# A change to a kernel

A Trainium2 kernel in raw Bass. Each change is traced through the code before it is run; then its result is given, and at the end why.

## The inputs

From the reference program:

~~~python
D_MODEL = 1024
BATCH = 1
SEQ = 1024
DEPTH = 1
N_META = 16
LEAD = 128
N_PAD = LEAD - N_META
BLOCK = 128
HG_HEADS = 8
HG_DK = 128
HG_DV = 128
HG_WIDTH = HG_HEADS * HG_DK
HG_CHUNK = 16
MLA_HEADS = 16
MLA_NOPE = 128
MLA_ROPE = 64
MLA_V = 128
MLA_Q_RANK = 384
MLA_KV_RANK = 256
MLA_SCALE = (MLA_NOPE + MLA_ROPE) ** -0.5
ROPE_BASE = 10000.0
PEER_HEADS = 8
PEER_NKEYS = 128
PEER_N = PEER_NKEYS * PEER_NKEYS
PEER_HALF = 128
PEER_QDIM = 2 * PEER_HALF
PEER_TOPK = 16
ALPHA = (2 * DEPTH) ** 0.25
BETA = (8 * DEPTH) ** -0.25
EPS = 1e-5
IN_SIZES = (HG_WIDTH, HG_WIDTH, HG_WIDTH, HG_WIDTH, MLA_Q_RANK, MLA_KV_RANK, MLA_ROPE, D_MODEL, D_MODEL)
IN_WIDTH = 4 * HG_WIDTH + MLA_Q_RANK + MLA_KV_RANK + MLA_ROPE + 2 * D_MODEL
kernel_name = 'hybrid_hgrn2_mla_peer_block'
_drawn_inputs = setup_inputs
def setup_inputs(seed: int = 0) -> dict:
    key = jax.random.key(seed)
    ks = jax.random.split(key, 20)
    nrm = jax.random.normal
    f32 = jnp.float32
    L = DEPTH
    return {
        'x': nrm(ks[0], (BATCH, SEQ, D_MODEL), f32),
        'meta_tokens': nrm(ks[1], (N_META, D_MODEL), f32),
        'hgrn_lb_logits': 0.1 * nrm(ks[2], (DEPTH + 1, HG_WIDTH), f32),
        'w_in': nrm(ks[3], (L, D_MODEL, IN_WIDTH), f32) * D_MODEL ** -0.5,
        'q_norm_gain': 1.0 + 0.01 * nrm(ks[4], (L, MLA_Q_RANK), f32),
        'kv_norm_gain': 1.0 + 0.01 * nrm(ks[5], (L, MLA_KV_RANK), f32),
        'w_uq': nrm(ks[6], (L, MLA_Q_RANK, MLA_HEADS * (MLA_NOPE + MLA_ROPE)), f32) * MLA_Q_RANK ** -0.5,
        'w_ukv': nrm(ks[7], (L, MLA_KV_RANK, MLA_HEADS * (MLA_NOPE + MLA_V)), f32) * MLA_KV_RANK ** -0.5,
        'hgrn_norm_gain': 1.0 + 0.01 * nrm(ks[8], (L, HG_WIDTH), f32),
        'w_proj_hgrn': nrm(ks[9], (L, HG_WIDTH, D_MODEL), f32) * HG_WIDTH ** -0.5,
        'w_proj_mla': nrm(ks[10], (L, MLA_HEADS * MLA_V, D_MODEL), f32) * (MLA_HEADS * MLA_V) ** -0.5,
        'w_out': nrm(ks[11], (L, D_MODEL, D_MODEL), f32) * (BETA * D_MODEL ** -0.5),
        'ln1_gain': 1.0 + 0.01 * nrm(ks[12], (L, D_MODEL), f32),
        'ln1_bias': 0.01 * nrm(ks[13], (L, D_MODEL), f32),
        'peer_query': nrm(ks[14], (L, D_MODEL, PEER_HEADS * PEER_QDIM), f32) * D_MODEL ** -0.5,
        'peer_sub_keys': nrm(ks[15], (L, PEER_HEADS, 2, PEER_NKEYS, PEER_HALF), f32) * PEER_HALF ** -0.5,
        'peer_u': nrm(ks[16], (L, PEER_N, D_MODEL), f32) * D_MODEL ** -0.5,
        'peer_v': nrm(ks[17], (L, PEER_N, D_MODEL), f32) * BETA,
        'ln2_gain': 1.0 + 0.01 * nrm(ks[18], (L, D_MODEL), f32),
        'ln2_bias': 0.01 * nrm(ks[19], (L, D_MODEL), f32),
    }
def setup_inputs(seed=0):
    import zlib
    import numpy as np
    out = dict(_drawn_inputs(seed))
    spreads = {}
    factors = {'q_norm_gain': 8.0,
     'kv_norm_gain': 8.0,
     'hgrn_norm_gain': 20.788,
     'ln2_gain': 33.629,
     'ln2_bias': 33.009}
    for name, (base, spread) in spreads.items():
        noise = np.random.default_rng([zlib.crc32(name.encode()), seed]).standard_normal(out[name].shape)
        drawn = base * np.exp(spread * noise) if base else spread * noise
        out[name] = jnp.asarray(drawn.astype(out[name].dtype))
    for name, factor in factors.items():
        out[name] = (out[name] * factor).astype(out[name].dtype)
    return out
~~~

## The kernel

This version passes the check below. Parts that the changes do not touch are left out, as marked.

~~~python
from contextlib import ExitStack
import numpy as np
import concourse.bass as bass
from concourse import mybir
F32 = mybir.dt.float32
U32 = mybir.dt.uint32
U8 = mybir.dt.uint8
ALU = mybir.AluOpType
ACT = mybir.ActivationFunctionType
AX = mybir.AxisListType.X
P = 128
D = 1024
KD = D // P
SEQ = 1024
META = 16
HALF = 256
NH = SEQ // HALF
NB = HALF // P
NBLK = SEQ // P
KEYS = META + SEQ
CHUNK = 16
PAIR = 2 * CHUNK
NPAIR = HALF // PAIR
HG = 8
MH = 16
QT, KVT = 3, 2
ROPE = 64
SCALE = float((128 + ROPE) ** -0.5)
PH = 8
TOP = 16
NSEL = PH * TOP
ALPHA = float(2 ** 0.25)
EPS = 1e-5
NEG = -1e30
DVC = 10 + NB
STEPS = 4
ROUNDS = NSEL // STEPS
GSLOT = STEPS * NB
GELU_A, GELU_B = 0.044715, 0.7978845608028654
C_ID, C_ONE, C_MA, C_NS, C_END = 0, P, 2 * P, 2 * P + HALF, 2 * P + 2 * HALF
C_CAUS = C_END + HALF
C_IOTA = C_CAUS + P
C_COS = C_IOTA + 32
C_SIN = C_COS + KEYS
C_W = C_SIN + KEYS
ARENA_W = 42400
def constants():
# ... lines 48 to 52 left out
    tl = t % P
    c[:, C_MA:C_MA + HALF] = (s[:, None] <= tl) & (s[:, None] // CHUNK == tl // CHUNK)
    c[:, C_NS:C_NS + HALF] = t % CHUNK != 0
    c[:, C_END:C_END + HALF] = t % CHUNK == CHUNK - 1
    c[:, C_CAUS:C_CAUS + P] = np.where(s[None, :] <= s[:, None], 0.0, NEG)
    c[:, C_IOTA:C_IOTA + 32] = np.arange(32) % 16
    inv = (np.float32(10000.0) ** (-np.arange(32, dtype=np.float32) / np.float32(32))).astype(np.float32)
    ang = np.arange(KEYS, dtype=np.float32)[None, :] * inv[:, None]
    c[:, C_COS:C_COS + KEYS] = np.tile(np.cos(ang), (4, 1))
    c[:, C_SIN:C_SIN + KEYS] = np.concatenate([-np.sin(ang), np.sin(ang)] * 2)
    cross = (s[:, None] // PAIR == tl // PAIR) & (s[:, None] // CHUNK % 2 == 0) & (tl // CHUNK % 2 == 1)
    return c, cross.astype(np.float32)
def build_program(nc, a):
    with ExitStack() as ctx:
        def sb(name, shape, dt=F32, where=ctx):
            return where.enter_context(nc.sbuf_tensor(name, shape, dt))
# ... lines 69 to 76 left out
        sem = {n: ctx.enter_context(nc.semaphore("s_" + n)) for n in names}
        got = [ctx.enter_context(nc.semaphore(f"s_got{i}")) for i in range(GSLOT)]
        stage_done = ctx.enter_context(nc.semaphore("s_stage_done"))
        def end_stage(eng, n):
            eng.drain().then_inc(stage_done, 1)
            eng.wait_ge(stage_done, 5 * n + 5)
        def apart(eng):
            eng.sem_inc(sem["apart"], 1)
        PS = ctx.enter_context(nc.psum_tensor("PS", [P, 8 * 512], F32))
        def bank(i):
            return PS[:, 512 * i:512 * i + HALF]
        def wide(i):
            return PS[:, 512 * i:512 * i + 512]
        C = sb("C", [P, C_W])
        MB = sb("MB", [P, HALF], U8)
        PV = sb("PV", [P, 29])
        small = sb("small", [P, 64])
        fcol = small[:, 56:59]
        LB, OML = small[:, 0:8], small[:, 8:16]
        EPSC = small[:, 16:17]
# ... lines 97 to 99 left out
        EIDX = sb("EIDX", [P, NB, NSEL], U32)
        GATE = sb("GATE", [P, NB, NSEL])
        XM = sb("XM", [P, KD, META])
        ident, ones = C[:, C_ID:C_ID + P], C[:, C_ONE:C_ONE + P]
        ARENA = sb("ARENA", [P, ARENA_W])
        top = [0]
        def at(off):
            top[0] = off
        def new(n):
            v = ARENA[:, top[0]:top[0] + n]
            top[0] += n
            assert top[0] <= ARENA_W
            return v
        def new3(x, y):
            return new(x * y).rearrange("p (x y) -> p x y", x=x)
        def new4(x, y, z):
            return new(x * y * z).rearrange("p (x y z) -> p x y z", x=x, y=y)
        at(0)
        ROW = [new(2 * D) for _ in range(GSLOT)]
        HB, ACC = new3(NB, D), new3(NB, D)
        IDX = [new(NB).bitcast(U32) for _ in range(STEPS)]
        ga_, gx_, gz_, gt_, gu_, gw_ = (new(GSLOT) for _ in range(6))
        st2 = new(16)
        BASE = top[0]
        XT = new3(KD, HALF)
        YH = new3(HG, HALF)
        YM = new3(MH, HALF)
# ... lines 127 to 151 left out
        V = new3(NBLK + 1, 2 * P)
        PR = [new(KEYS) for _ in range(2)]
# ... lines 154 to 156 left out
        MIX = new3(KD, HALF)
# ... lines 158 to 161 left out
        HT = new3(KD, HALF)
        XK = new3(NB, D)
# ... lines 164 to 166 left out
        WO = new3(KD, D)
# ... lines 168 to 188 left out
        def jobs_of(hf):
            nfull = NB * (hf + 1)
            out = [("qrA", None), ("qn", 0), ("qrB", None), ("qn", 1)]
            out += [("kn", (e, c, min(512, META + HALF * (hf + 1) - c)))
                    for c in range(0, META + HALF * (hf + 1), 512) for e in range(2)]
            out += [("v", (j, 2)) for j in range(0, nfull, 2)] + [("v", (nfull, 1))]
            return [(what, arg, 7 - i % 2, i // 2) for i, (what, arg) in enumerate(out)]
        def bank_jobs(hf, b):
            return sum(j[2] == b for j in jobs_of(hf))
        def before(count, hf, u):
            return count(hf) * u + 8 * sum(count(x) for x in range(hf))
        def groups_of(hf):
            out, n = [], 0
            for i in range(2 * NB):
                tiles = list(range(NB * hf + i % NB + 2))
                here = []
                for c in range(0, len(tiles), 4):
                    here.append((tiles[c:c + 4], 3 + n % 2, n // 2))
                    n += 1
                out.append(here)
            return out
        def bank_groups(hf, b):
            return sum(g[1] == b for here in groups_of(hf) for g in here)
        def keys_of(hf, b):
            return META + HALF * hf + P * (b + 1)
        def rows_of(hf, b, tile):
            return P if tile < NB * hf + b + 1 else META
        def cols(b):
            return slice(P * b, P * b + P)
# ... lines 218 to 275 left out
        def _(pe):
            def mm(out, lhsT, rhs, start, stop):
                return pe.matmul(out, lhsT, rhs, start=start, stop=stop, skip_group_check=True)
            def product(out, w, x, n=KD):
                for kt in range(n):
                    last = mm(out, w(kt), x(kt), kt == 0, kt == n - 1)
                return last
# ... lines 283 to 302 left out
            for hf in range(NH):
                def project(g, name):
# ... lines 305 to 310 left out
                    for i in range(NB if name == "I" else 1):
                        for kt in range(KD):
                            if name == "I":
                                last = mm(bank(b)[:, cols(i)], XT[:, kt, cols(i)], w[:, kt, :], kt == 0, kt == KD - 1)
                            else:
                                last = mm(bank(b), w[:, kt, :], XT[:, kt, :], kt == 0, kt == KD - 1)
                            if kt == KD - 1 and i == (NB if name == "I" else 1) - 1:
                                last.then_inc(sem[name], 1)
                            yield
                def all_of(steps):
                    for _ in steps:
                        pass
                def head(g, following):
                    pe.wait_ge(sem["ks32"], g + 1)
                    pe.wait_ge(sem["st"], g * NPAIR)
# ... lines 326 to 343 left out
                    more = iter(())
                    if following:
                        def both():
                            yield from project(g + 1, "F")
                            yield from project(g + 1, "G")
                        more = both()
                    pe.wait_ge(sem["qd32"], g + 1)
                    for p in range(NPAIR):
# ... lines 352 to 356 left out
                        mm(u, ksT[r:r + 32, c:c + P], isb[r:r + 32, c:c + P], True, True).then_inc(sem["St"], 1)
                        next(more, None)
                        next(more, None)
                        if p == 0:
                            pe.wait_ge(sem["S0"], g + 1)
                        else:
                            pe.wait_ge(sem["st"], g * NPAIR + p)
                        mm(bank(6)[:, 32 * p:32 * p + 32], Spp[p % 2], qd32[:, 32 * p:32 * p + 32], False,
                           True).then_inc(sem["inter"], 1)
                    all_of(more)
                    if following:
                        all_of(project(g + 1, "Q"))
                    pe.wait_ge(sem["sq"], g + 1)
                    mm(bank(4), ones, sqh, True, True).then_inc(sem["ms"], 1)
                    if following:
                        all_of(project(g + 1, "I"))
                pe.wait_ge(sem["xt_in"], 16 * hf + 16)
                for name in "FGQI":
                    all_of(project(HG * hf, name))
                with pe.Fori(0, HG - 1) as h:
                    head(h + HG * hf, True)
# ... lines 378 to 399 left out
                def pair(u):
                    G = u + 8 * hf
# ... lines 402 to 423 left out
                    def scores(i):
                        e, b = divmod(i, NB)
                        nk = keys_of(hf, b)
                        pe.wait_ge(sem["exp"], G * 2 * NB + i)
                        for c in range(0, nk, 512):
                            n = min(512, nk - c)
                            mm(PS[:, c:c + n], qn[e][:, cols(b)], kn[e][:, c:c + n], True, False)
                            last = mm(PS[:, c:c + n], qr[ROPE * e:ROPE * e + ROPE, cols(b)],
                                      krT[ROPE * e:ROPE * e + ROPE, c:c + n], False, True)
                        last.then_inc(sem["Sm"], 1)
                    def turn(i, group):
                        tiles, bk, n = group
                        pe.wait_ge(sem[f"pe{bk}"], before(lambda x: bank_groups(x, bk), hf, u) + n)
                        for s, t in enumerate(tiles):
                            r = rows_of(hf, i % NB, t)
                            last = pe.transpose(wide(bk)[0:r, cols(s)], PR[i % 2][:, P * t:P * t + r], ident)
                        last.then_inc(sem[f"pt{bk}"], 1)
                    def values(i, group):
                        e, b = divmod(i, NB)
                        tiles, bk, n = group
                        pe.wait_ge(sem[f"pe{bk}"], before(lambda x: bank_groups(x, bk), hf, u) + (n + 1))
                        for s, t in enumerate(tiles):
                            r = rows_of(hf, b, t)
                            last = mm(bank(5)[:, cols(b)], V[0:r, t, cols(e)], PTs[bk - 3][0:r, cols(s)],
                                      t == 0, r < P)
                        last.then_inc(sem[f"pv{bk}"], 1)
                    def output(i):
                        pe.wait_ge(sem["pn"], G * 2 * NB + (i + 1))
                        if i % NB == 0:
                            pe.wait_ge(sem["OE"], G * 2 + i // NB)
                        for n, group in enumerate(groups[i]):
                            turn(i, group)
                            if n:
                                values(i, groups[i][n - 1])
                        values(i, groups[i][-1])
# ... lines 459 to 466 left out
                with pe.Fori(0, KD) as n:
                    N = n + KD * hf
# ... lines 469 to 487 left out
                with pe.Fori(0, PH) as h:
                    H = h + PH * hf
# ... lines 490 to 496 left out
                        pe.wait_ge(sem["pqe"], H * 2 + (j + 1))
                        pe.wait_ge(sem["pse"], H * 2 + j)
                        for b in range(NB):
                            last = mm(bank(2 + j)[:, cols(b)], qT[j][:, cols(b)], wsk[:, j, :], True, True)
                        last.then_inc(sem["ps"], 1)
                end_stage(pe, 6 * hf + 5)
            end_stage(pe, 6 * NH)
        @block.scalar
        def _(act):
            def run(out, in_, func, done, **kw):
                return act.activation(out, in_, func, **kw).then_inc(sem[done], 1)
            def tanh(R, p):
                act.wait_ge(sem["g_z"], R * 2 * STEPS + (2 * p + 2))
                run(gt_[:, NB * p:NB * p + NB], gz_[:, NB * p:NB * p + NB], ACT.Tanh, "g_th", scale=GELU_B)
            def weigh(R, p):
                act.wait_ge(sem["g_w"], R * 2 * STEPS + (2 * p + 2))
                v = ROW[NB * p + 1][:, D:2 * D]
                run(v, v, ACT.Copy, "g_v", scale=gw_[:, NB * p + 1:NB * p + 2])
            def norm2(c):
                for b in range(NB):
                    n = NB * c + b
                    act.wait_ge(sem["q1"], 3 * n)
                    run(junk, ACC[:, b, :], ACT.Copy, "q1", accum_out=st2[:, 8 * b:8 * b + 1])
                    act.wait_ge(sem["q2"], n + 1)
                    act.wait_ge(sem["q1"], 3 * n + 1)
                    run(junk, ACC[:, b, :], ACT.Square, "q1", bias=st2[:, 8 * b + 1:8 * b + 2],
                        accum_out=st2[:, 8 * b + 2:8 * b + 3])
                    act.wait_ge(sem["q1"], 3 * n + 2)
                    run(st2[:, 8 * b + 3:8 * b + 4], st2[:, 8 * b + 2:8 * b + 3], ACT.Sqrt, "q1", scale=1.0 / D,
                        bias=EPSC)
            act.wait_ge(sem["lb_ready"], 3)
            run(small[:, 24:40], small[:, 24:40], ACT.Exp, "lb_ready")
            act.wait_ge(sem["m_F"], HG)
            run(msg, PS[:, 0:P], ACT.Sigmoid, "m_act")
            act.wait_ge(sem["m_I"], HG)
            run(miT[0:META, :], PS[0:META, 512:512 + HG * P], ACT.Copy, "m_act")
            act.wait_ge(sem["m_pe"], 1)
            run(mksT[0:META, :], PS[0:META, 1536:1536 + HG * P], ACT.Copy, "m_act")
            for hf in range(NH):
                def forget(g):
                    act.wait_ge(sem["F"], g + 1)
                    act.wait_ge(sem["f"], g * 2)
                    run(sg, bank(0), ACT.Sigmoid, "sig")
                def gate(g):
                    act.wait_ge(sem["G"], g + 1)
                    act.wait_ge(sem["t2"], g)
                    run(sg2, bank(1), ACT.Sigmoid, "sigG")
                def inputs(g):
                    act.wait_ge(sem["I"], g + 1)
                    act.wait_ge(sem["inter"], g * NPAIR)
                    run(isb, bank(3), ACT.Copy, "isb")
                def head(g, h, following):
                    act.wait_ge(sem["T"], g + 1)
                    act.wait_ge(sem["inter"], g * NPAIR)
                    run(ksT, bank(5), ACT.Copy, "ksT")
                    R = h + ROUNDS * (hf - 1)
                    for p in range(STEPS):
                        if hf:
                            tanh(R, p)
                            if p:
                                weigh(R, p - 1)
                        if following and p == 1:
                            forget(g + 1)
                    if following:
                        gate(g + 1)
                    if hf:
                        weigh(R, STEPS - 1)
                    act.wait_ge(sem["inter"], g * NPAIR + NPAIR)
                    act.wait_ge(sem["ms"], g)
                    run(sqh, bank(6), ACT.Square, "sq")
                    act.wait_ge(sem["ms"], g + 1)
                    act.wait_ge(sem["rs"], g)
                    run(std, bank(4), ACT.Sqrt, "std", scale=1.0 / P, bias=EPSC)
                    if following:
                        inputs(g + 1)
                forget(HG * hf)
                gate(HG * hf)
                inputs(HG * hf)
                with act.Fori(0, HG - 1) as h:
                    head(h + HG * hf, h, True)
                head(HG * hf + HG - 1, HG - 1, False)
                end_stage(act, 6 * hf)
                for i in range(QT + KVT):
                    act.wait_ge(sem["cj"], 7 * hf + i + 1)
                    run(csq[:, i, :], bank(i), ACT.Square, "csq")
                act.wait_ge(sem["mq"], hf + 1)
                run(cstd, bank(7), ACT.Sqrt, "stdq", scale=1.0 / (QT * P), bias=EPSC)
                act.wait_ge(sem["mkv"], hf + 1)
                act.wait_ge(sem["rsq"], hf + 1)
                run(cstd, bank(7), ACT.Sqrt, "stdkv", scale=1.0 / (KVT * P), bias=EPSC)
                if hf == 0:
                    act.wait_ge(sem["m_pe"], 3)
                    run(mcsq.rearrange("p a b -> p (a b)"), bank(7)[:, 0:KVT * META], ACT.Square, "m_act")
                    act.wait_ge(sem["m_pe"], 4)
                    run(mstd, bank(0)[:, 0:META], ACT.Sqrt, "m_act", scale=1.0 / (KVT * P), bias=EPSC)
                end_stage(act, 6 * hf + 1)
                groups = groups_of(hf)
                with act.Fori(0, 8) as u:
                    G = u + 8 * hf
                    for what, arg, b, n in jobs_of(hf):
                        if b == 7:
                            continue
                        act.wait_ge(sem["j6"], before(lambda x: bank_jobs(x, 6), hf, u) + (n + 1))
                        if what == "qn":
                            run(qn[arg], bank(6), ACT.Copy, "e6")
                        elif what == "kn":
                            e, c, n_ = arg
                            run(kn[e][:, c:c + n_], wide(6)[:, 0:n_], ACT.Copy, "e6")
                        else:
                            j, many = arg
                            r = P if many == 2 else META
                            run(V[0:r, j:j + many, :], wide(6)[0:r, 0:256 * many], ACT.Copy, "e6")
                        if hf and n < STEPS:
                            tanh(u * 2 + (ROUNDS * (hf - 1) + 8), n)
                            if n:
                                weigh(u * 2 + (ROUNDS * (hf - 1) + 8), n - 1)
                    if hf:
                        weigh(u * 2 + (ROUNDS * (hf - 1) + 8), STEPS - 1)
                    def copy_turned(i):
                        for tiles, bk, n in groups[i]:
                            if bk == 3:
                                act.wait_ge(sem["pt3"], before(lambda x: bank_groups(x, 3), hf, u) + (n + 1))
                                act.wait_ge(sem["pv3"], before(lambda x: bank_groups(x, 3), hf, u) + n)
                                full = [t for t in tiles if rows_of(hf, i % NB, t) == P]
                                if full:
                                    one = act.activation(PTs[0][:, 0:P * len(full)], wide(3)[:, 0:P * len(full)],
                                                         ACT.Copy)
                                if len(full) < len(tiles):
                                    s = len(full)
                                    one = act.activation(PTs[0][0:META, cols(s)], wide(3)[0:META, cols(s)], ACT.Copy)
                                one.then_inc(sem["pe3"], 1)
                        if i % NB == NB - 1:
                            act.wait_ge(sem[f"pv{bk}"], before(lambda x: bank_groups(x, bk), hf, u) + (n + 1))
                            run(YM[:, bass.ds(u * 2 + i // NB, 1), :], bank(5), ACT.Copy, "OE")
                    for i in range(2 * NB):
# ... lines 632 to 637 left out
                        if hf:
                            tanh(u * 2 + (ROUNDS * (hf - 1) + 9), i)
                            if i:
                                weigh(u * 2 + (ROUNDS * (hf - 1) + 9), i - 1)
                    copy_turned(2 * NB - 1)
                    if hf:
                        weigh(u * 2 + (ROUNDS * (hf - 1) + 9), STEPS - 1)
                end_stage(act, 6 * hf + 2)
                with act.Fori(0, KD) as n:
                    N = n + KD * hf
# ... lines 648 to 653 left out
                    if hf:
                        for p in range(STEPS):
                            tanh(n + (ROUNDS * (hf - 1) + 24), p)
                            if p:
                                weigh(n + (ROUNDS * (hf - 1) + 24), p - 1)
                        weigh(n + (ROUNDS * (hf - 1) + 24), STEPS - 1)
                end_stage(act, 6 * hf + 3)
                if hf:
# ... lines 662 to 681 left out
                def queries_and_scores(H):
                    for j in range(2):
                        act.wait_ge(sem["pq"], H * 2 + (j + 1))
                        act.wait_ge(sem["ps"], H * 2 + j)
                        run(qT[j], bank(j), ACT.Copy, "pqe")
                    for j in range(2):
                        act.wait_ge(sem["ps"], H * 2 + (j + 1))
                        act.wait_ge(sem["t2nd"], H * 2)
                        run(SS[:, j, :, :], bank(2 + j), ACT.Copy, "pse")
                def softmax(H):
                    act.wait_ge(sem["gmx"], H + 1)
                    act.wait_ge(sem["dvc"], H * DVC)
                    run(ge, gd, ACT.Exp, "gex")
# ... lines 695 to 700 left out
            with act.Fori(0, ROUNDS) as q:
                for p in range(STEPS):
                    tanh(q + ROUNDS * (NH - 1), p)
                    if p:
                        weigh(q + ROUNDS * (NH - 1), p - 1)
                weigh(q + ROUNDS * (NH - 1), STEPS - 1)
            end_stage(act, 6 * NH)
            norm2(NH - 1)
        @block.vector
        def _(dve):
            tt, ts, stt = dve.tensor_tensor, dve.tensor_scalar, dve.scalar_tensor_tensor
            def experts(R, first):
                def weight(p):
                    K = R * STEPS + p
                    mine = slice(NB * p, NB * p + NB)
                    dve.wait_ge(sem["g_th"], K + 1)
                    stt(gu_[:, mine], gt_[:, mine], 1.0, ga_[:, mine], ALU.add, ALU.mult).then_inc(sem["g_w"], 1)
                    yield
                    dve.wait_ge(sem["g_w"], K * 2 + 1)
                    k = first + p
                    stt(gw_[:, mine].unsqueeze(2), gu_[:, mine].unsqueeze(2), 0.5, GATE[:, :, bass.ds(k, 1)],
                        ALU.mult, ALU.mult).then_inc(sem["g_w"], 1)
                    yield
                    dve.wait_ge(sem["g_w"], K * 2 + 2)
                    dve.wait_ge(sem["accv"], K)
                    stt(ACC[:, 0, :], ROW[NB * p][:, D:2 * D], gw_[:, NB * p:NB * p + 1], ACC[:, 0, :],
                        ALU.mult, ALU.add).then_inc(sem["accv"], 1)
                for p in range(STEPS):
                    K = R * STEPS + p
                    mine = slice(NB * p, NB * p + NB)
                    before_ = weight(p - 1) if p else iter(())
                    for b in range(NB):
                        s = NB * p + b
                        dve.wait_ge(got[s], R * 16 + 16)
                        dve.tensor_tensor_reduce(ROW[s][:, 0:D], ROW[s][:, 0:D], HB[:, b, :], 1.0, 0.0, ALU.mult,
                                                 ALU.add, ga_[:, s:s + 1]).then_inc(sem["g_dot"], 1)
                        next(before_, None)
                        yield
                    dve.wait_ge(sem["g_dot"], K * NB + NB)
                    stt(gx_[:, mine], ga_[:, mine], GELU_A, ga_[:, mine], ALU.mult, ALU.mult
                        ).then_inc(sem["g_z"], 1)
                    next(before_, None)
                    dve.wait_ge(sem["g_z"], K * 2 + 1)
                    stt(gz_[:, mine], gx_[:, mine], 1.0, ga_[:, mine], ALU.add, ALU.mult).then_inc(sem["g_z"], 1)
                    yield
                for _ in weight(STEPS - 1):
                    pass
            def norm2(c):
                dve.wait_ge(sem["q_in"], 16 * (c + 2))
                for b in range(NB):
                    n = NB * c + b
                    dve.wait_ge(sem["q1"], 3 * n + 1)
                    ts(st2[:, 8 * b + 1:8 * b + 2], st2[:, 8 * b:8 * b + 1], -1.0 / D, None, ALU.mult
                       ).then_inc(sem["q2"], 1)
                    dve.wait_ge(sem["q1"], 3 * n + 3)
# ... lines 756 to 762 left out
                    tt(ACC[:, b, :], ACC[:, b, :], LN2[:, 1, :], ALU.add).then_inc(sem["qd"], 1)
            def all_of(steps):
                for _ in steps:
                    pass
            NOTSTART, END = C[:, C_NS:C_NS + HALF], C[:, C_END:C_END + HALF]
# ... lines 768 to 802 left out
            for hf in range(NH):
                def chain(g):
                    dve.wait_ge(sem["sig"], g + 1)
                    dve.wait_ge(sem["k"], g)
                    dve.wait_ge(sem["ebi"], g)
                    dve.wait_ge(sem["est"], g)
                    dve.wait_ge(sem["qd16"], g)
                    ts(f, sg, fcol[:, 1:2], fcol[:, 0:1], ALU.mult, ALU.add).then_inc(sem["f"], 2)
                    yield
                    dve.wait_ge(sem["f"], g * 2 + 2)
                    tt(fm[:, 0:HALF], f, NOTSTART, ALU.mult).then_inc(sem["fm"], 1)
                    yield
                    dve.wait_ge(sem["fm"], g + 1)
                    dve.wait_ge(sem["ks16"], g)
                    dve.tensor_tensor_scan(est[:, ::-1], fm[:, HALF:0:-1], END[:, ::-1], 0.0, ALU.mult, ALU.add
                                           ).then_inc(sem["est"], 1)
                    tt(fs, f, fm[:, 0:HALF], ALU.subtract).then_inc(sem["fs"], 1)
                    yield
                    dve.wait_ge(sem["fs"], g + 1)
                    dve.wait_ge(sem["D"], g)
                    dve.wait_ge(sem["qd32"], g)
                    dve.tensor_tensor_scan(eb, fm[:, 0:HALF], fs, 0.0, ALU.mult, ALU.add).then_inc(sem["eb"], 1)
                    yield
                    dve.wait_ge(sem["eb"], g + 1)
                    dve.wait_ge(sem["ki"], g)
                    dve.reciprocal(ebi, eb).then_inc(sem["ebi"], 1)
                def queries(g):
                    dve.wait_ge(sem["Q"], g + 1)
                    dve.wait_ge(sem["M2"], g)
                    dve.wait_ge(sem["qd32"], g)
                    tt(qd16, bank(2), eb, ALU.mult).then_inc(sem["qd16"], 1)
                def gate(g):
                    dve.wait_ge(sem["sigG"], g + 1)
                    dve.wait_ge(sem["y"], g)
                    tt(t2, bank(1), sg2, ALU.mult).then_inc(sem["t2"], 1)
                def columns(g, h):
                    dve.wait_ge(sem["f"], g * 2)
                    apart(dve)
                    dve.tensor_copy(fcol[:, 0:1], LB[:, bass.ds(h, 1)]).then_inc(sem["fcol"], 1)
                    dve.tensor_copy(fcol[:, 1:2], OML[:, bass.ds(h, 1)]).then_inc(sem["fcol"], 1)
                    dve.wait_ge(sem["fcol"], g * 2 + 2)
                def head(g, h, following):
                    dve.wait_ge(sem["M1"], g + 1)
                    dve.wait_ge(sem["inter"], g * NPAIR)
                    tt(sc, bank(4), C[:, C_MA:C_MA + HALF], ALU.mult).then_inc(sem["sA"], 1)
                    dve.wait_ge(sem["y1"], g)
                    apart(dve)
                    dve.tensor_copy(fcol[:, 2:3], PV[:, bass.ds(h + 16, 1)]).then_inc(sem["gcol"], 1)
                    dve.tensor_copy(Spp[0], S_all[:, bass.ds(h, 1), :]).then_inc(sem["S0"], 1)
                    dve.wait_ge(sem["M2"], g + 1)
                    dve.wait_ge(sem["sA"], g + 1)
                    apart(dve)
                    dve.copy_predicated(sc, MB[:], bank(5)).then_inc(sem["sc"], 1)
                    dve.wait_ge(sem["D"], g + 1)
                    dve.wait_ge(sem["S0"], g + 1)
                    ex = experts(h + ROUNDS * (hf - 1), h * STEPS) if hf else iter(())
                    following_gates = iter(())
                    for p in range(NPAIR):
                        dve.wait_ge(sem["St"], g * NPAIR + (p + 1))
                        dve.wait_ge(sem["inter"], g * NPAIR + p)
                        if p:
                            dve.wait_ge(sem["st"], g * NPAIR + p)
                        stt(Spp[(p + 1) % 2], Spp[p % 2], Dp[:, p:p + 1], bank(7 if p % 2 == 0 else 5)[:, 0:P],
                            ALU.mult, ALU.add).then_inc(sem["st"], 1)
                        next(ex, None)
                        if p % 2:
                            next(ex, None)
                        if p == 4 and following:
                            columns(g + 1, h + 1)
                            following_gates = chain(g + 1)
                        if p >= 4:
                            next(following_gates, None)
                    dve.wait_ge(sem["st"], g * NPAIR + NPAIR)
                    apart(dve)
                    dve.tensor_copy(S_all[:, bass.ds(h, 1), :], Spp[0]).then_inc(sem["Sb"], 1)
                    all_of(following_gates)
                    all_of(ex)
                    if following:
                        queries(g + 1)
                    dve.wait_ge(sem["std"], g + 1)
                    dve.wait_ge(sem["y"], g)
                    dve.reciprocal(rs, std).then_inc(sem["rs"], 1)
                    dve.wait_ge(sem["rs"], g + 1)
                    stt(y1, bank(6), fcol[:, 2:3], rs, ALU.mult, ALU.mult).then_inc(sem["y1"], 1)
                    dve.wait_ge(sem["y1"], g + 1)
                    tt(YH[:, bass.ds(h, 1), :], y1.unsqueeze(1), t2.unsqueeze(1), ALU.mult).then_inc(sem["y"], 1)
                    if following:
                        gate(g + 1)
                    dve.wait_ge(sem["Sb"], g + 1)
                    apart(dve)
                columns(HG * hf, 0)
                all_of(chain(HG * hf))
                gate(HG * hf)
                queries(HG * hf)
                with dve.Fori(0, HG - 1) as h:
                    head(h + HG * hf, h, True)
                head(HG * hf + HG - 1, HG - 1, False)
                end_stage(dve, 6 * hf)
                t0 = META + HALF * hf
                dve.wait_ge(sem["stdq"], hf + 1)
                dve.reciprocal(crs, cstd).then_inc(sem["rsq"], 1)
                dve.wait_ge(sem["rsq"], hf + 1)
                for i in range(QT):
                    stt(cqn[:, i, :], bank(i), PV[:, 24 + i:25 + i], crs, ALU.mult, ALU.mult).then_inc(sem["cn"], 1)
                dve.wait_ge(sem["stdkv"], hf + 1)
                dve.wait_ge(sem["cn"], QT * hf + QT)
                dve.reciprocal(crs, cstd).then_inc(sem["rskv"], 1)
                dve.wait_ge(sem["rskv"], hf + 1)
                for i in range(KVT):
                    stt(ckvn[:, i, t0:t0 + HALF], bank(QT + i), PV[:, 27 + i:28 + i], crs, ALU.mult, ALU.mult
                        ).then_inc(sem["ckn"], 1)
                dve.wait_ge(sem["cj"], 7 * hf + 7)
                tt(kta, bank(5), C[:, C_COS + t0:C_COS + t0 + HALF], ALU.mult).then_inc(sem["krA"], 1)
                tt(ktb, bank(6), C[:, C_SIN + t0:C_SIN + t0 + HALF], ALU.mult).then_inc(sem["krB"], 1)
                dve.wait_ge(sem["krA"], hf + 1)
                dve.wait_ge(sem["krB"], hf + 1)
                tt(krT[:, t0:t0 + HALF], kta, ktb, ALU.add).then_inc(sem["kr"], 1)
                if hf == 0:
                    dve.wait_ge(sem["m_act"], 5)
                    dve.reciprocal(mrs, mstd).then_inc(sem["m_dve"], 1)
                    dve.wait_ge(sem["m_dve"], 6)
                    for i in range(KVT):
                        stt(ckvn[:, i, 0:META], bank(7)[:, META * i:META * i + META], PV[:, 27 + i:28 + i], mrs,
                            ALU.mult, ALU.mult).then_inc(sem["m_dve"], 1)
                    tt(mka, bank(7)[:, 2 * META:3 * META], C[:, C_COS:C_COS + META], ALU.mult
                       ).then_inc(sem["m_dve"], 1)
                    tt(mkb, bank(7)[:, 3 * META:4 * META], C[:, C_SIN:C_SIN + META], ALU.mult
                       ).then_inc(sem["m_dve"], 1)
                    dve.wait_ge(sem["m_dve"], 10)
                    tt(krT[:, 0:META], mka, mkb, ALU.add).then_inc(sem["m_dve"], 1)
                end_stage(dve, 6 * hf + 1)
                groups = groups_of(hf)
                with dve.Fori(0, 8) as u:
                    G = u + 8 * hf
                    for what, arg, b, n in jobs_of(hf):
                        if b == 6:
                            continue
                        if n == 0 and hf:
                            ex = experts(u * 2 + (ROUNDS * (hf - 1) + 8), u * (2 * STEPS) + 8 * STEPS)
                        dve.wait_ge(sem["j7"], before(lambda x: bank_jobs(x, 7), hf, u) + (n + 1))
                        if what == "qrA":
                            dve.wait_ge(sem["e7"], before(lambda x: bank_jobs(x, 7), hf, u))
                            tt(qra, bank(7), C[:, C_COS + t0:C_COS + t0 + HALF], ALU.mult).then_inc(sem["e7"], 1)
                        elif what == "qrB":
                            tt(qrb, bank(7), C[:, C_SIN + t0:C_SIN + t0 + HALF], ALU.mult).then_inc(sem["qrb"], 1)
# ... lines 948 to 952 left out
                        else:
                            j, many = arg
                            r = P if many == 2 else META
                            dve.tensor_copy(V[0:r, j:j + many, :], wide(7)[0:r, 0:256 * many]).then_inc(sem["e7"], 1)
                        if hf and n < STEPS:
                            for _ in range(3):
                                next(ex)
                    if hf:
                        all_of(ex)
                        ex = experts(u * 2 + (ROUNDS * (hf - 1) + 9), u * (2 * STEPS) + 9 * STEPS)
                    def copy_turned(i):
                        for tiles, bk, n in groups[i]:
                            if bk == 4:
                                dve.wait_ge(sem["pt4"], before(lambda x: bank_groups(x, 4), hf, u) + (n + 1))
                                dve.wait_ge(sem["pv4"], before(lambda x: bank_groups(x, 4), hf, u) + n)
                                full = [t for t in tiles if rows_of(hf, i % NB, t) == P]
                                if full:
                                    one = dve.tensor_copy(PTs[1][:, 0:P * len(full)], wide(4)[:, 0:P * len(full)])
                                if len(full) < len(tiles):
                                    s = len(full)
                                    one = dve.tensor_copy(PTs[1][0:META, cols(s)], wide(4)[0:META, cols(s)])
                                one.then_inc(sem["pe4"], 1)
                    for i in range(2 * NB):
# ... lines 976 to 982 left out
                        dve.wait_ge(sem["mx"], G * 2 * NB + (i + 1))
                        ts(smx[:, 2 + i % 2:3 + i % 2], smx[:, i % 2:i % 2 + 1], -SCALE, None, ALU.mult
                           ).then_inc(sem["ngm"], 1)
                        if i:
# ... lines 987 to 991 left out
                        if hf:
                            for _ in range(3):
                                next(ex)
                    copy_turned(2 * NB - 1)
                    if hf:
                        all_of(ex)
                end_stage(dve, 6 * hf + 2)
                with dve.Fori(0, KD) as n:
                    N = n + KD * hf
                    ex = experts(n + (ROUNDS * (hf - 1) + 24), n * STEPS + 24 * STEPS) if hf else iter(())
                    for _ in range(6):
                        next(ex, None)
                    dve.wait_ge(sem["pya"], N + 1)
                    dve.wait_ge(sem["sga"], N + 1)
# ... lines 1006 to 1011 left out
                    tt(MIX[:, bass.ds(n, 1), :], mm1.unsqueeze(1), mm2.unsqueeze(1), ALU.add).then_inc(sem["mix"], 1)
                    all_of(ex)
                end_stage(dve, 6 * hf + 3)
                if hf:
# ... lines 1016 to 1018 left out
                for b in range(NB):
# ... lines 1020 to 1031 left out
                    dve.wait_ge(sem["nd"], 4 * n + 1)
                    ts(st1[:, c0 + 2:c0 + 3], st1[:, c0 + 2:c0 + 3], -1.0 / D, None, ALU.mult
                       ).then_inc(sem["n2"], 1)
                    dve.wait_ge(sem["n4"], n + 1)
# ... lines 1036 to 1045 left out
                with dve.Fori(0, PH) as h:
                    H = h + PH * hf
                    sets = [(j, b) for j in range(2) for b in range(NB)]
                    def wave(op, n, k, name, base):
                        for s in range(n):
                            op(s).then_inc(sem[name], 1)
                        dve.wait_ge(sem[name], base + n * k)
                        apart(dve)
# ... lines 1054 to 1058 left out
                    S = lambda s: SS[:, s // NB, s % NB, :]
# ... lines 1060 to 1081 left out
                    tt(gd, bv, bv[:, :, 0:1].to_broadcast([P, NB, TOP]), ALU.subtract).then_inc(sem["gmx"], 1)
                    ts(bs2[:, :, :, 0], bs, 4, None, ALU.logical_shift_right).then_inc(sem["dvc"], 1)
                    ts(bs2[:, :, :, 1], bs, 15, None, ALU.bitwise_and).then_inc(sem["dvc"], 1)
                    dve.wait_ge(sem["dvc"], H * DVC + 2)
                    dve.tensor_copy(bsf, bs2).then_inc(sem["dvc"], 1)
# ... lines 1087 to 1115 left out
            with dve.Fori(0, ROUNDS) as q:
                all_of(experts(q + ROUNDS * (NH - 1), q * STEPS))
            end_stage(dve, 6 * NH)
            norm2(NH - 1)
        @block.gpsimd
        def _(pool):
            tt, ts = pool.tensor_tensor, pool.tensor_scalar
            def gather(R, first, p):
                K = R * STEPS + p
                if not (isinstance(R, int) and R == 0):
                    pool.wait_ge(sem["accv"], (R - 1) * STEPS + (p + 1))
                    pool.wait_ge(sem["accp"], (R - 1) * STEPS + (p + 1))
                    apart(pool)
                pool.tensor_copy(IDX[p].unsqueeze(2), EIDX[:, :, bass.ds(first + p, 1)]).then_inc(sem["gidx"], 1)
                pool.wait_ge(sem["gidx"], K + 1)
                apart(pool)
                for b in range(NB):
                    pool.indirect_dma_start(ROW[NB * p + b], None, a["uv"], bass.IndirectOffsetOnAxis(
                        ap=IDX[p][:, b:b + 1], axis=0)).then_inc(got[NB * p + b], 16)
            def first_round(c):
                for p in range(STEPS):
                    gather(ROUNDS * c, 0, p)
            def experts(R, first, p, more=True):
                K = R * STEPS + p
                pool.wait_ge(sem["g_v"], K + 1)
                pool.wait_ge(sem["accp"], K)
                tt(ACC[:, 1, :], ACC[:, 1, :], ROW[NB * p + 1][:, D:2 * D], ALU.add).then_inc(sem["accp"], 1)
                if more:
                    gather(R + 1, first + STEPS, p)
            halves = lambda x: x.rearrange("p (n z t) -> p n z t", z=2, t=CHUNK)
            pool.wait_ge(sem["m_dve"], 2)
            ts(mk, mf, -1.0, 1.0, ALU.mult, ALU.add).then_inc(sem["m_pool"], 1)
            pool.wait_ge(sem["m_pool"], 1)
            pool.wait_ge(sem["m_dve"], 4)
            tt(mks, mk, mest, ALU.mult).then_inc(sem["m_pool"], 1)
            for hf in range(NH):
                if hf:
                    first_round(hf - 1)
                def keys(g):
                    pool.wait_ge(sem["f"], g * 2 + 2)
                    pool.wait_ge(sem["ks16"], g)
                    pool.wait_ge(sem["ki"], g)
                    apart(pool)
                    ts(k, f, -1.0, 1.0, ALU.mult, ALU.add).then_inc(sem["k"], 1)
                    pool.wait_ge(sem["k"], g + 1)
                    pool.wait_ge(sem["est"], g + 1)
                    pool.wait_ge(sem["M2"], g)
                    tt(ks16, k, est, ALU.mult).then_inc(sem["ks16"], 1)
                    pool.wait_ge(sem["eb"], g + 1)
                    pool.wait_ge(sem["ks16"], g + 1)
                    pool.wait_ge(sem["T"], g)
                    tt(halves(ks32)[:, :, 0, :], halves(ks16)[:, :, 0, :],
                       ends[:, :, 1, :].to_broadcast([P, NPAIR, CHUNK]), ALU.mult).then_inc(sem["ks32a"], 1)
                    pool.tensor_copy(halves(ks32)[:, :, 1, :], halves(ks16)[:, :, 1, :]).then_inc(sem["ks32"], 1)
                    pool.wait_ge(sem["ebi"], g + 1)
                    pool.wait_ge(sem["M1"], g)
                    tt(ki, k, ebi, ALU.mult).then_inc(sem["ki"], 1)
                def queries(g):
                    pool.wait_ge(sem["eb"], g + 1)
                    pool.wait_ge(sem["st"], g * NPAIR)
                    tt(Dp.unsqueeze(2), ends[:, :, 0, :], ends[:, :, 1, :], ALU.mult).then_inc(sem["D"], 1)
                    pool.wait_ge(sem["qd16"], g + 1)
                    pool.wait_ge(sem["inter"], g * NPAIR)
                    tt(halves(qd32)[:, :, 1, :], halves(qd16)[:, :, 1, :],
                       ends[:, :, 0, :].to_broadcast([P, NPAIR, CHUNK]), ALU.mult).then_inc(sem["qd32a"], 1)
                    pool.tensor_copy(halves(qd32)[:, :, 0, :], halves(qd16)[:, :, 0, :]).then_inc(sem["qd32"], 1)
                def round_and_next(h, following):
                    for p in range(STEPS):
                        if hf:
                            experts(h + ROUNDS * (hf - 1), h * STEPS, p)
                        if following and p == 1:
                            keys(h + (HG * hf + 1))
                    if following:
                        queries(h + (HG * hf + 1))
                ends = halves(eb)[:, :, :, CHUNK - 1:CHUNK]
                keys(HG * hf)
                queries(HG * hf)
                with pool.Fori(0, HG - 1) as h:
                    round_and_next(h, True)
                round_and_next(HG - 1, False)
                end_stage(pool, 6 * hf)
                end_stage(pool, 6 * hf + 1)
                with pool.Fori(0, 8) as u:
                    def step(j):
                        if hf:
                            experts(u * 2 + (ROUNDS * (hf - 1) + 8 + j // STEPS),
                                    u * (2 * STEPS) + (8 + j // STEPS) * STEPS, j % STEPS)
                    for j in range(STEPS - 1):
                        step(j)
                    for i in range(2 * NB):
                        nk = keys_of(hf, i % NB)
                        pool.wait_ge(sem["rcp"], (u + 8 * hf) * 2 * NB + (i + 1))
                        apart(pool)
                        ts(PR[i % 2][:, 0:nk], PR[i % 2][:, 0:nk], smx[:, 6 + i % 2:7 + i % 2], 1.0, ALU.mult,
                           ALU.mult).then_inc(sem["pn"], 1)
                        step(STEPS - 1 + i)
                    step(2 * STEPS - 1)
                end_stage(pool, 6 * hf + 2)
                if hf:
                    with pool.Fori(0, KD - 1) as n:
                        for p in range(STEPS):
                            experts(n + (ROUNDS * (hf - 1) + 24), n * STEPS + 24 * STEPS, p)
                    for p in range(STEPS):
                        experts(ROUNDS * hf - 1, NSEL - STEPS, p, more=False)
                for s in range(3, 6):
                    end_stage(pool, 6 * hf + s)
            first_round(NH - 1)
            with pool.Fori(0, ROUNDS - 1) as q:
                for p in range(STEPS):
                    experts(q + ROUNDS * (NH - 1), q * STEPS, p)
            for p in range(STEPS):
                experts(ROUNDS * NH - 1, NSEL - STEPS, p, more=False)
            end_stage(pool, 6 * NH)
def program(nc, a, out):
    build_program(nc, {**a, "out": out})
def kernel(**inputs):
    import concourse.bacc as bacc
    from concourse.bass_utils import run_bass_kernel_spmd
    x, w_in = inputs["x"][0], inputs["w_in"][0]
    w = {k: inputs[k][0] for k in ("w_uq", "w_ukv", "w_proj_hgrn", "w_proj_mla", "w_out", "peer_query",
                                   "peer_sub_keys", "peer_u", "peer_v")}
    def tiles(m):
        return m.reshape(-1, P, m.shape[1]).transpose(1, 0, 2)
    consts, cross = constants()
    q, f, i, g = (w_in[:, D * n:D * n + D] for n in range(4))
    whg = np.stack([tiles(m).reshape(P, KD, HG, P) for m in (f, g, q, i)])
    o = 4 * D
    cq, ckv, kr = w_in[:, o:o + 384], w_in[:, o + 384:o + 640], w_in[:, o + 640:o + 704]
    ga, gb = w_in[:, o + 704:o + 704 + D], w_in[:, o + 704 + D:]
    swap = np.concatenate([kr[:, 32:], kr[:, :32]], 1)
# ... lines 1246 to 1275 left out
    a = {k[3:]: nc.dram_tensor(k, v.shape, mybir.dt.from_np(v.dtype), kind="ExternalInput").ap()
         for k, v in arrays.items()}
    out = nc.dram_tensor("out_0", (NH, P, NB, D), F32, kind="ExternalOutput").ap()
# ... lines 1279 to 1282 left out
~~~

## The check

Each version is built for the chip and then run in the instruction-level simulator with its race detector on. The run must end, and the outputs must be finite and agree with the reference within bounds. A version can fail by a data race, a semaphore race, a deadlock, NaN or inf, wrong values, a read of memory that it has not written, or a refusal by the build. The simulator fills memory that was never written with NaN and refuses most reads of bytes that still belong to an earlier tile.

## Change 1, to the kernel above

~~~diff
--- before.py
+++ after.py
@@ -865,8 +865,6 @@
                         stt(Spp[(p + 1) % 2], Spp[p % 2], Dp[:, p:p + 1], bank(7 if p % 2 == 0 else 5)[:, 0:P],
                             ALU.mult, ALU.add).then_inc(sem["st"], 1)
                         next(ex, None)
-                        if p % 2:
-                            next(ex, None)
                         if p == 4 and following:
                             columns(g + 1, h + 1)
                             following_gates = chain(g + 1)
@@ -876,18 +874,21 @@
                     apart(dve)
                     dve.tensor_copy(S_all[:, bass.ds(h, 1), :], Spp[0]).then_inc(sem["Sb"], 1)
                     all_of(following_gates)
-                    all_of(ex)
                     if following:
                         queries(g + 1)
+                    next(ex, None)
                     dve.wait_ge(sem["std"], g + 1)
                     dve.wait_ge(sem["y"], g)
                     dve.reciprocal(rs, std).then_inc(sem["rs"], 1)
+                    next(ex, None)
                     dve.wait_ge(sem["rs"], g + 1)
                     stt(y1, bank(6), fcol[:, 2:3], rs, ALU.mult, ALU.mult).then_inc(sem["y1"], 1)
                     dve.wait_ge(sem["y1"], g + 1)
                     tt(YH[:, bass.ds(h, 1), :], y1.unsqueeze(1), t2.unsqueeze(1), ALU.mult).then_inc(sem["y"], 1)
+                    next(ex, None)
                     if following:
                         gate(g + 1)
+                    all_of(ex)
                     dve.wait_ge(sem["Sb"], g + 1)
                     apart(dve)
                 columns(HG * hf, 0)
@@ -1185,8 +1186,8 @@
                             experts(h + ROUNDS * (hf - 1), h * STEPS, p)
                         if following and p == 1:
                             keys(h + (HG * hf + 1))
-                    if following:
-                        queries(h + (HG * hf + 1))
+                        if following and p == 2:
+                            queries(h + (HG * hf + 1))
                 ends = halves(eb)[:, :, :, CHUNK - 1:CHUNK]
                 keys(HG * hf)
                 queries(HG * hf)
~~~

### Trace

1. The diff, hunk by hunk.
 - DVE `head`, inside the `NPAIR` loop: the extra `next(ex, None)` on odd `p` goes. It touches when the `experts` work is issued (`ga_`, `gx_`, `gz_`, `gu_`, `gw_`, `ACC[:, 0, :]`; `got`, `g_dot`, `g_z`, `g_w`, `accv`).
 - DVE `head`, after the loop: `all_of(ex)` moves from before `queries(g + 1)` to after `gate(g + 1)`. Single `next(ex, None)` calls are put after `queries`, after the `rs` reciprocal and after the `YH` write.
 - Pool `round_and_next`: `queries(...)` moves from after the `p` loop to inside it at `p == 2`, after `experts(..., 2)`. It touches `Dp`, `qd32`, and `D`, `qd32a`, `qd32`.

2. Constants: `HALF = 256`, `NB = 2`, `PAIR = 32`, `NPAIR = 8`, `STEPS = 4`, `ROUNDS = 128 / 4 = 32`. The DVE `experts` generator yields once per `b` (two) and once after the second `g_z`, so 3 yields per step and 12 in all. Resume 3 issues `g_z` up to R*8+2, resume 6 up to R*8+4, resume 9 up to R*8+6, resume 12 up to R*8+8.

3. Half 0: `ex` is `iter(())` and the Pool's `experts` is guarded by `if hf`. DVE's instruction order is unchanged. On Pool, `keys` at `p == 1` is followed by `queries` at `p == 2` with nothing between, the old order. Half 0 is unaffected.

4. Half 1, first head: `h = 0`, `g = 8`, `R = 0 + 32 * 0 = 0`. `first_round(0)` gathers all eight slots, so each `got[s]` can reach 16 without DVE. Resumes in the new loop: p=0 gives 1, p=1 gives 2, p=2 gives 3, p=3 gives 4, p=4 gives 5. In the old loop the odd trips added one each, so 7 resumes were done at p=4.

5. Does anything at p=4 need the lost resumes? After resume 5 the code runs `if p == 4 and following`: `columns(9, 1)` waits for `f` >= 18, which `chain(8)` already gave by steps of 2. Then `next(following_gates, None)` enters `chain(9)`, whose first line is `dve.wait_ge(sem["sig"], g + 1)`, so `sig` >= 10.

6. Who gives the tenth `sig`? Only ACT `forget(9)`. `forget(8)` before the loop gave the ninth. In ACT `head(8, 0, True)` the order is `tanh(R, 0)`; then at p=1 `tanh(R, 1)`, `weigh(R, 0)`, and only then `forget(g + 1)`. `tanh(R, 1)` begins with `act.wait_ge(sem["g_z"], R * 2 * STEPS + (2 * p + 2))`, which is `g_z` >= 4.

7. Where does `g_z` stand? Resume 3 brought it to 2. Resumes 4 and 5 issue only the dot products for slots 2 and 3 of step 1, plus `weight(0)`'s two `g_w` increments. (The second `next(before_, None)` occurs within resume 5, before its yield.) The two increments to 4 belong to resume 6, which is at p=5. DVE is in its in-order stream at the `sig` wait of p=4, so resume 6 cannot be reached. ACT waits for `g_z` 4, DVE for `sig` 10: a cycle.

8. Could other engines break it? `g_z` is incremented only by DVE `experts`, and `sig` only by ACT `forget`. PE feeds bank 0 through `F`, but `forget` is not reached. The omitted lines of PE `project` and `head` cannot raise either semaphore's producer past its own wait. In the old version, 7 resumes at p=4 had already put `g_z` at 4 and `g_w` at 2, so ACT could go through to `forget(9)`. The Trainium skill's page on debugging hangs names an unsatisfiable set of semaphore waits as a hang's cause; this is one.

9. Second hunk, taken alone: after the loop, 8 resumes plus the one after `queries` make 9, so `g_z` is 6. DVE then waits for `std` >= 9. ACT reaches the `std` Sqrt only after `tanh(R, 3)` (`g_z` >= 8) and `weigh(R, 3)` (`g_w` >= 8), both of which need resumes from behind the `std` wait. This is a second cycle, independent of the first, and it would also catch the last head, where `following` is false.

10. Pool hunk: at `p == 2`, `queries(9)` waits for `eb` 10, `st` 72, `qd16` 10 and `inter` 72. DVE issues `qd16` in `queries(g + 1)` before the remaining expert work, and none of these waits needs Pool's `experts(..., 3)` of the same head. Its `Dp` and `qd32` writes keep their `st` and `inter` waits. No fault stands out here; the delay of one accumulate and its gather costs time only.

11. Weighing: half 0 runs as before. In the first head of half 1, DVE at p=4 and ACT at its second `tanh` wait on each other on every schedule, and the `std` cycle would follow if that one were absent. No new unordered access comes ahead of it, since the moved instructions keep their waits. The forecast is a hang before any expert round completes.

Verdict before the run: it deadlocks (chance of passing: 2 in 100).

### Result

The version deadlocked.

~~~text
DeadlockException: Deadlock detected!
simulate(): machine quiescent with 23 timeline(s) still parked — deadlock:
  Core 0: DVE waits for ACT, ACT waits for DVE.
  The program has branches, so an instruction said to be still to come may never run.
  Core 0: DVE is stuck at I-5709 (EventSemaphore, just before kernel.py:810): s_sig (Sem114) is 9 and must be >= 10. ACT I-3660 (Activation, kernel.py:507) would add 1, but comes 5 instructions after I-3651, where ACT is stuck; 4 more instructions would add to it.
  Core 0: ACT is stuck at I-3651 (Activation, kernel.py:507): s_g_z (Sem223) is 2 and must be >= 4. DVE I-5655 (TensorScalarPtr, kernel.py:740) adds 1 on each pass of its loop, and DVE is stuck in that loop at I-5709; 127 more instructions would add to it.
  Core 0: PE is stuck at I-1448 (Matmult, kernel.py:278): s_st (Sem1
~~~

## Trying a fix

Steps 5 to 7 found it: `s_sig` 9 of 10 is DVE's line, `s_g_z` 2 of 4 ACT's. PE's line is cut. The repair owes resume 6 before `chain`, and, for step 9's cycle, every resume before the `std` wait; the thin loop can stay.

~~~diff
--- before.py
+++ after.py
@@ -867,4 +867,5 @@
                         next(ex, None)
                         if p == 4 and following:
+                            next(ex, None)
                             columns(g + 1, h + 1)
                             following_gates = chain(g + 1)
@@ -877,5 +878,5 @@
                     if following:
                         queries(g + 1)
-                    next(ex, None)
+                    all_of(ex)
                     dve.wait_ge(sem["std"], g + 1)
                     dve.wait_ge(sem["y"], g)
~~~

Resume 6 now brings `g_z` to 4 ahead of the tenth `sig`, so `forget(g + 1)` can run. The loop ends after nine resumes; `all_of(ex)` gives `g_z` and `g_w` 8 before `std`. The later calls find `ex` empty. The main risk is a dependence in left-out PE lines, or one hidden behind the moved Pool `queries`; its printed waits are all served by DVE before the remaining expert work, so a pass is likely. Chance of passing: 89 in 100.

The patched version passed the check.

The pass confirms the patched `head` in the simulator (not run on a chip). The patch cures the cycles but gives up the expert work behind the `std` wait; the later `next(ex, None)` calls are empty. Reordering ACT `head` was another place. "The loop ends after nine resumes" holds only with `following`; the last head has eight. "all served by DVE" is false for `inter`, which PE increments.

## Why change 1 failed

The rule, from the code and the message, is that an engine's stream stops at an unmet wait, so increments behind it do not come until that wait is met; where meeting it needs them, they never come. Before the change, the odd-trip resumes protected the first wait, and `all_of(ex)` ahead of `queries(g + 1)` protected the later one. A chip would hang too (not run): the Trainium skill's page on debugging hangs lists unsatisfiable semaphore waits as a cause.

The trace in hindsight. The forecast was right. Steps 5 to 7 decided it. Two details are false, and neither bears on the verdict. Step 8 puts `g_w` at 2 after 7 resumes in the old loop, but resume 7 also issues `weight(1)`'s first increment, so `g_w` is 3 there; `weigh(R, 0)` needs only 2. Step 9 says the second hunk "taken alone" leaves 8 resumes after the loop, but that count needs the first hunk too: with the odd-trip resumes kept, the loop makes 12 and the one after `queries` finishes the generator, so the `std` wait would close no cycle. With both hunks the count is 9 resumes before the `std` wait, as step 9 has it. Step 8 speaks of unprinted PE lines, but its conclusion rests on the printed `sig` and `g_z` producers. The second cycle of step 9 was not reached in the failing run; the patched version does not have it, because `all_of(ex)` now finishes the generator ahead of the `std` wait. The pass also bears out step 10 in the simulator: the early Pool `queries` stands unchanged there and raised no objection.

To carry over. When work of an interleaved generator is resumed less often or later on one engine, count the increments it has issued at each later wait of that engine, and compare them with what the partner engine must see before it can satisfy that wait.
